# A change to a kernel

A Trainium2 kernel in raw Bass. Each change is traced through the code before it is run; then its result is given, and at the end why.

## The inputs

From the reference program:

~~~python
D_MODEL = 1024
BATCH = 1
SEQ = 1024
DEPTH = 1
DEC_BATCH = 8
DEC_SEQ = 8
PAST_LEN = 1024
PAGE_SIZE = 128
D_MIX = D_MODEL
H_DIFF = 4
QK_HEAD_DIM = D_MIX // 16
V_HEAD_DIM = 2 * QK_HEAD_DIM
DIFF_WIDTH = H_DIFF * V_HEAD_DIM
A_GROUPS = 4
A_WIDTH = D_MIX - DIFF_WIDTH
A_GROUP_DIM = A_WIDTH // A_GROUPS
CHUNK = 128
Q_COLS = H_DIFF * 2 * QK_HEAD_DIM
K_COLS = Q_COLS
V_COLS = DIFF_WIDTH
IN_COLS = Q_COLS + K_COLS + V_COLS + 2 * A_WIDTH
D_FF = 11 * D_MODEL // 4
CONV_W = 3
REL_BUCKETS = 32
REL_MAX_EXACT = REL_BUCKETS // 2
REL_MAX_DIST = 128
Q_BLOCK = 128
NORM_EPS = 1e-6
SUBLN_EPS = 1e-5
NEG_INF = -1e30
kernel_name = "hymba_diffattn_chunkmlp_convffn_step"
_drawn_inputs = setup_inputs
def setup_inputs(seed: int = 0) -> dict:
    key = jax.random.key(seed)
    ks = jax.random.split(key, 32)
    f = jnp.float32
    n_pages = PAST_LEN // PAGE_SIZE
    n_pool = (DEC_BATCH * n_pages * 5) // 4
    def nrm(k, shape, scale=1.0):
        return jax.random.normal(k, shape, f) * scale
    def gain(k, shape):
        return 1.0 + 0.05 * jax.random.normal(k, shape, f)
    page_table = jax.random.permutation(ks[5], n_pool)[:DEC_BATCH * n_pages]
    page_table = page_table.reshape(DEC_BATCH, n_pages).astype(jnp.int32)
    return {
        "x_prompt": nrm(ks[0], (BATCH, SEQ, D_MODEL)),
        "x_sample": nrm(ks[1], (DEC_BATCH, DEC_SEQ, D_MODEL)),
        "cache_k": nrm(ks[2], (DEPTH, n_pool, PAGE_SIZE, H_DIFF, 2 * QK_HEAD_DIM)),
        "cache_v": nrm(ks[3], (DEPTH, n_pool, PAGE_SIZE, H_DIFF, V_HEAD_DIM)),
        "state_conv": nrm(ks[4], (DEPTH, DEC_BATCH, CONV_W - 1, 2 * D_FF)),
        "page_table": page_table,
        "rel_bias": nrm(ks[6], (REL_BUCKETS, H_DIFF), 0.5),
        "norm_mix_pre": gain(ks[7], (DEPTH, D_MODEL)),
        "norm_mix_post": gain(ks[8], (DEPTH, D_MODEL)),
        "norm_ffn_pre": gain(ks[9], (DEPTH, D_MODEL)),
        "norm_ffn_post": gain(ks[10], (DEPTH, D_MODEL)),
        "w_in": nrm(ks[11], (DEPTH, D_MODEL, IN_COLS), D_MODEL ** -0.5),
        "lambda_q1": nrm(ks[12], (DEPTH, QK_HEAD_DIM), 0.1),
        "lambda_k1": nrm(ks[13], (DEPTH, QK_HEAD_DIM), 0.1),
        "lambda_q2": nrm(ks[14], (DEPTH, QK_HEAD_DIM), 0.1),
        "lambda_k2": nrm(ks[15], (DEPTH, QK_HEAD_DIM), 0.1),
        "subln_gain": gain(ks[16], (DEPTH, V_HEAD_DIM)),
        "sgu_ln_gain": gain(ks[17], (DEPTH, A_WIDTH)),
        "sgu_ln_bias": nrm(ks[18], (DEPTH, A_WIDTH), 0.02),
        "w_spatial": nrm(ks[19], (DEPTH, A_GROUPS, CHUNK, CHUNK), CHUNK ** -0.5),
        "b_spatial": 1.0 + nrm(ks[20], (DEPTH, A_GROUPS, CHUNK), 0.02),
        "w_out": nrm(ks[21], (DEPTH, D_MIX, D_MODEL), D_MIX ** -0.5),
        "w_up": nrm(ks[22], (DEPTH, D_MODEL, 2 * D_FF), D_MODEL ** -0.5),
        "conv_w": nrm(ks[23], (DEPTH, CONV_W, 2 * D_FF), CONV_W ** -0.5),
        "conv_b": nrm(ks[24], (DEPTH, 2 * D_FF), 0.02),
        "w_down": nrm(ks[25], (DEPTH, D_FF, D_MODEL), D_FF ** -0.5),
    }
def setup_inputs(seed=0):
    import zlib
    import numpy as np
    out = dict(_drawn_inputs(seed))
    spreads = {}
    factors = {'lambda_q2': 64.0,
     'sgu_ln_bias': 2.993,
     'b_spatial': 15.268,
     'conv_b': 3.468,
     'lambda_q1': 4.275,
     'subln_gain': 5.384}
    for name, (base, spread) in spreads.items():
        noise = np.random.default_rng([zlib.crc32(name.encode()), seed]).standard_normal(out[name].shape)
        drawn = base * np.exp(spread * noise) if base else spread * noise
        out[name] = __import__('jax').numpy.asarray(drawn.astype(out[name].dtype))
    for name, factor in factors.items():
        out[name] = (out[name] * factor).astype(out[name].dtype)
    return out
~~~

## The kernel

This version passes the check below. Parts that the changes do not touch are left out, as marked.

~~~python
import math
from contextlib import ExitStack
import numpy as np
import concourse.bass as bass
from concourse import mybir
ALU = mybir.AluOpType
ACT = mybir.ActivationFunctionType
AX = mybir.AxisListType
F32 = mybir.dt.float32
F32R = mybir.dt.float32r
I32 = mybir.dt.int32
P = 128
D = 1024
KD = D // P
SEQ = 1024
QB = SEQ // P
NB, DS = 8, 8
# ... lines 18 to 21 left out
STEPS = SEQ // P + 1
H, DH, DV = 4, 64, 128
PAGE, NPAGE = 128, 8
FF = 2816
JF = FF // P
# ... lines 27 to 32 left out
BUCKETS, MAX_EXACT, MAX_DIST = 32, 16, 128
LINE = 3 * P - 1
def rows(s):
    return P if s < STEPS - 1 else NS
# ... lines 37 to 72 left out
def _program(ctx, nc, x_prompt, x_sample, cache_k, cache_v, state_conv, page_table, rel_bias,
# ... lines 74 to 94 left out
    ident = keep.put("ident", [P, P])
    identr = keep.put("identr", [P, P], F32R)
    gain = keep.put("gain", [P, D])
    sub_gain = keep.put("sub_gain", [P, DV])
    small = keep.put("small", [P, 256])
    neg_half = small[:, 0:1]
    ssq = small[:, 16:32]
    rstd = small[:, 32:48]
# ... lines 103 to 119 left out
    stat = keep.put("stat", [P, 128])
# ... lines 121 to 153 left out
    GC = 256
# ... lines 155 to 158 left out
    x_in = norm.put("x_in", [P, 3, D])
# ... lines 160 to 173 left out
    rel_sb = early.put("rel_sb", [BUCKETS, H])
    rel_rep = early.put("rel_rep", [BUCKETS + 1, H, P])
    lines_sb = early.put("lines_sb", [BUCKETS + 1, LINE])
    line_out = early.put("line_out", [P, H, LINE])
# ... lines 178 to 230 left out
    st_nat = prj.put("st_nat", [P, 6, P])
    cw_nat = prj.put("cw_nat", [2 * JF, 4, P])
# ... lines 233 to 235 left out
    y_acc = ffn.put("y_acc", [P, STEPS, D])
    wd_raw = ffn.put("wd_raw", [P, 2, D])
    wd_hi = ffn.put("wd_hi", [P, 2, D], F32R)
    wd_lo = ffn.put("wd_lo", [P, 2, D], F32R)
    wu_hi = ffn.put("wu_hi", [P, 2, KD, P], F32R)
    wu_lo = ffn.put("wu_lo", [P, 2, KD, P], F32R)
    stT = ffn.put("stT", [P, 48, NB, 2])
    cpT = ffn.put("cpT", [P, 2 * JF, 2])
    cw = ffn.put("cw", [P, 4, 2, JF])
# ... lines 245 to 251 left out
    PS = ctx.enter_context(nc.psum_tensor("PS", [P, 8, 512], F32))
    def sem(name):
        return ctx.enter_context(nc.semaphore(name))
    dve_step, pool_step = sem("dve_step"), sem("pool_step")
    steps = {id(dve_step): 0, id(pool_step): 0}
    def own_step(eng, step):
        steps[id(step)] += 1
# ... lines 259 to 264 stand in the diff
    nrm_ready = sem("nrm_ready")
    xt_ready = sem("xt_ready")
    xt_hi_ready = sem("xt_hi_ready")
    xt_lo_ready = sem("xt_lo_ready")
    w_loaded = [sem(f"w_loaded{i}") for i in range(2)]
    w_hi_ready = sem("w_hi_ready")
    w_lo_ready = sem("w_lo_ready")
# ... lines 272 to 291 left out
    setup_loaded = sem("setup_loaded")
    rep_ready = sem("rep_ready")
    line_ready = sem("line_ready")
    line_taken = sem("line_taken")
# ... lines 296 to 313 left out
    y_out = [y_prompt[0, P * s:P * (s + 1), :] for s in range(STEPS - 1)] + [y_sample.rearrange("b t d -> (b t) d")]
    x_tiles = [x_prompt[0, P * s:P * (s + 1), :] for s in range(STEPS - 1)] + \
# ... lines 316 to 326 left out
    for g, (kind, half) in enumerate(GROUPS):
# ... lines 328 to 357 left out
    NSTEP = H * QB
    OB = 4
# ... lines 360 to 414 left out
    ynrm_ready = sem("ynrm_ready")
# ... lines 416 to 419 left out
    st_turned = sem("st_turned")
    st_taken = sem("st_taken")
# ... lines 422 to 430 left out
    wd_lo_ready = sem("wd_lo_ready")
# ... lines 432 to 438 left out
    silu_ready = sem("silu_ready")
    prod_ready = sem("prod_ready")
    g_hi_ready = sem("g_hi_ready")
# ... lines 442 to 447 stand in the diff
    y_stored = sem("y_stored")
    OUT_BASE = 16 * len(GROUPS)
    UP_BASE = OUT_BASE
# ... lines 451 to 474 left out
        return 4 + ring.index((kind, n)) % 2
    Y_BANK = [4, 6]
    TURN_BANK = [0, 3, 1, 2]
# ... lines 478 to 483 stand in the diff
    YJ = 2 * STEPS
    block = ctx.enter_context(nc.Block())
    def iterations(eng, body):
        body(0, True, False)
        with eng.Fori(1, NIT - 1) as i:
            body(i, False, False)
        body(NIT - 1, False, True)
    def load_smp_bias(eng):
        eng.wait_ge(line_stored, 16)
        eng.wait_ge(sbias_zero, 1)
        for b2 in range(2):
            for h in range(H):
                for m in range(2):
                    r = 32 * h + 16 * b2 + 8 * m
                    base = h * P * LINE + P - 1
                    eng.dma_start(smp_bias[r:r + 8, 0:P], bass.AP(toeplitz, base, [[LINE - 1, 8], [1, P]])).then_inc(sbias_loaded, 16)
                    c = P + DS * (6 + b2)
                    eng.dma_start(smp_bias[r:r + 8, c:c + DS],
                                  bass.AP(toeplitz, base + P, [[LINE - 1, 8], [1, DS]])).then_inc(sbias_loaded, 16)
    def state_rows(states, q, n):
        return states[0].rearrange("b r (j c) -> j (b r) c", c=P)[8 * q:8 * q + n]
    def load_w(sp, p):
        kind, half = GROUPS[p // 2]
# ... lines 507 to 537 stand in the diff
            if s == 4:
                for p in range(2, 4):
                    sp.wait_ge(w_lo_ready, p - 1)
                    load_w(sp, p)
            if s == 5:
                sp.dma_start(ws_nat[:], w_spatial[0].rearrange("g t s -> t g s")).then_inc(gate_loaded, 16)
                sp.wait_ge(bd_zero, 1)
                for b in range(NB):
                    o = slice(DS * b, DS * (b + 1))
# ... lines 547 to 550 left out
        for p in range(4, 2 * len(GROUPS)):
            sp.wait_ge(w_lo_ready, p - 1)
            load_w(sp, p)
# ... lines 554 to 559 left out
        skewed = bass.AP(toeplitz, P - 1, [[LINE - 1, P], [P * LINE, H], [1, 2 * P]])
# ... lines 561 to 584 left out
        sp.wait_ge(w_lo_ready, 2 * len(GROUPS))
        load_keys(0)
        v_jobs = [n for n, job in enumerate(jobs) if job[0] == "v"]
        for i, n in enumerate(v_jobs):
            kind, g, half, f, s = jobs[n]
            if half == 1:
                sp.wait_ge(*took[n])
                sp.dma_start(v_out[s], v_all[0:rows(s), s, :]).then_inc(rows_stored, 16)
# ... lines 593 to 601 left out
        sp.wait_ge(score_ready, 2 * QB * (H - 1))
# ... lines 603 to 610 left out
        sp.dma_start(gain_post[:], norm_mix_post[0:1, :].to_broadcast([P, D])).then_inc(gain_loaded, 16)
        sp.dma_start(gain2[:], norm_ffn_pre[0:1, :].to_broadcast([P, D])).then_inc(gain_loaded, 16)
        sp.wait_ge(o_ready, NSTEP)
        for t in range(STEPS + 1):
            if t < STEPS:
# ... lines 616 to 619 left out
                sp.dma_start(x_res[0:rows(t), t % 2, :], x_tiles[TILES[t]]).then_inc(xres_loaded[t % 2], 16)
            if t == 1:
                sp.wait_ge(pv_ready, NB)
                for q in range(6):
                    n = min(8, 2 * JF - 8 * q)
                    sp.dma_start(st_nat[0:16 * n, q, :], state_rows(state_conv, q, n)).then_inc(st_loaded, 16)
                for w in range(3):
                    sp.dma_start(cw_nat[:, w, :], conv_w[0, w].rearrange("(j c) -> j c", c=P)).then_inc(cw_loaded, 16)
                sp.dma_start(cw_nat[:, 3, :], conv_b[0].rearrange("(j c) -> j c", c=P)).then_inc(cw_loaded, 16)
            if t >= 1:
                sp.wait_ge(xmid_ready, t)
                sp.dma_start(y_out[TILES[t - 1]], x_mid[0:rows(t - 1), (t - 1) % 2, :]).then_inc(xmid_stored[(t - 1) % 2], 16)
# ... lines 632 to 635 left out
        sp.wait_ge(xt_lo_ready, 2 * STEPS + 2 * STEPS)
        for i in range(2):
            sp.wait_ge(xmid_stored[i], 16 * ((STEPS + 1 - i) // 2))
        sp.dma_start(gain[:], norm_ffn_post[0:1, :].to_broadcast([P, D])).then_inc(gain_loaded, 16)
        def load_ffn(i, first, last):
# ... lines 641 to 644 left out
                sp.dma_start(wu_raw[:, t % 2], src).then_inc(w_loaded[t % 2], 16)
            for e in range(2):
                if not first:
# ... lines 648 to 661 stand in the diff
            kind, g, half, f, c = jobs[n]
            act.wait_ge(job_ready, n + 1)
            if kind == "va":
                nc.scalar.activation(va[0:rows(c), c, GC * half:GC * half + GC], PS[0:rows(c), bank_of[n], 0:GC],
# ... lines 666 to 672 left out
            else:
                if c >= 2:
                    act.wait_ge(krow_stored[c % 2], 16 * (c // 2))
                nc.scalar.copy(k_rows[0:rows(c), c % 2, :], PS[0:rows(c), bank_of[n], :]).then_inc(act_took, 1)
                act.wait_ge(act_took, took[n][1])
                act.dma_start(k_out[c], k_rows[0:rows(c), c % 2, :]).then_inc(krow_stored[c % 2], 16)
        def xt_hi(s):
            for h in range(2):
# ... lines 681 to 697 stand in the diff
                act_split_w(act, 1)
            if s == 4:
                act.wait_ge(line_taken, H)
                act.dma_start(bass.AP(toeplitz, 0, [[LINE, P], [P * LINE, H], [1, LINE]]), line_out[:]).then_inc(line_stored, 16)
        xt_hi(STEPS - 1)
        act.wait_ge(ws_turned, 1)
        nc.scalar.copy(wsT[:], PS[:, 2, :].rearrange("p (g t) -> p g t", g=AG)).then_inc(ws_taken, 1)
        act.wait_ge(ws_turned, 2)
        nc.scalar.copy(wbT[:], PS[0:NS, 3, 0:AG * NS].rearrange("p (g t) -> p g t", g=AG)).then_inc(ws_taken, 1)
# ... lines 707 to 711 left out
        for n, (kind, g, half, f, c) in enumerate(jobs):
            if g > split - 1 and g + 1 < len(GROUPS) and g + 1 > split:
                split = g + 1
                act_split_w(act, split)
# ... lines 716 to 718 left out
        nc.scalar.copy(bias_hi[:], bias_raw[:]).then_inc(bias_hi_ready, 1)
        last_q_took = max(took[n][1] for n, job in enumerate(jobs) if job[0] == "q")
        act.wait_ge(dve_took, last_q_took)
        nc.scalar.copy(sq[:], qT[:, :, 0:NS]).then_inc(sqk_ready, 1)
        nc.scalar.copy(sk[:], kT[:, :, 0:NS]).then_inc(sqk_ready, 1)
        def take_keys(n):
# ... lines 725 to 729 left out
            nc.scalar.copy(kt[:, u % 2, :, P * p:P * p + P], src).then_inc(kt_ready[0], 1)
# ... lines 731 to 740 left out
        def take_turned(i):
            for t in range(turns(i)):
# ... lines 743 to 747 left out
                nc.scalar.copy(at_sb[:, i % 2, w], PS[:, ring_bank("turn", at_turn), 0:w.stop - w.start]).then_inc(at_taken, 1)
# ... lines 749 to 754 left out
        def take_out(g):
            act.wait_ge(ot_ready, g + 1)
            c0 = NS + P * (min(width(OB * g), width(OB * g + OB - 1)) - 1)
            bank = ring_bank("out", g) if g < NSTEP // OB - 1 else 0
            nc.scalar.copy(res[:, g * OB // QB, c0:c0 + P * OB], PS[:, bank, :]).then_inc(ot_taken, 1)
# ... lines 760 to 890 left out
        def ffn_act(i, first, last):
            def split(t, ahead):
# ... lines 893 to 896 left out
                nc.scalar.copy(wu_hi[:, (t + ahead) % 2], wu_raw[:, (t + ahead) % 2]).then_inc(wu_hi_ready, 1)
# ... lines 898 to 901 left out
            for t in range(3 if last else 4):
# ... lines 903 to 907 left out
                nc.scalar.copy(h[:].rearrange("p (c t) -> p c t", c=3), PS[:, 3 * half:3 * half + 3, 0:CW]).then_inc(h_ready, 1)
                nc.scalar.copy(hsw[:, half, e, :, 2:], PS[:, 3 * half, 0:NS].rearrange("p (b q) -> p b q", b=NB)).then_inc(hs_ready, 1)
# ... lines 910 to 916 left out
                if not (last and t >= 2):
# ... lines 918 to 921 left out
                else:
                    act.wait_ge(prod_ready, 2 * i + e + 1)
                    if not first:
                        act.wait_ge(down_ready, YJ * i)
                    nc.scalar.copy(g_hi[:, e, :], conv[:, 1, :]).then_inc(g_hi_ready, 1)
                    if t == 1:
                        for k in range(2):
                            act.wait_ge(wd_loaded[k], 16 * i + 16)
                            nc.scalar.copy(wd_hi[:, k, :], wd_raw[:, k, :]).then_inc(wd_hi_ready, 1)
        iterations(act, ffn_act)
        def last_up(c):
            act.wait_ge(up_ready, 4 * NIT + c)
            if c == 0:
                act.wait_ge(tap_ready, 4 * NIT - 2)
            nc.scalar.copy(h_sb[1][:, CHUNKS[c]], PS[:, 3 + c, 0:CW]).then_inc(h_ready, 1)
            if c == 0:
                nc.scalar.copy(hsw[:, 1, 1, :, 2:], PS[:, 3, 0:NS].rearrange("p (b q) -> p b q", b=NB)).then_inc(hs_ready, 1)
                act.wait_ge(g_lo_ready, 2 * NIT - 1)
            act.wait_ge(h_ready, 4 * NIT + c)
            nc.scalar.activation(conv[:, 1, KEPT[c]], h_sb[1][:, KEPT[c]], ACT.Identity, bias=cwi[:, 3, 1, 1:2],
                                 scale=cwi[:, 2, 1, 1:2]).then_inc(conv_ready, 1)
        def last_hi(c):
            act.wait_ge(prod_ready, 2 * NIT + c)
# ... lines 945 to 950 stand in the diff
        last_up(2)
        last_hi(1)
        last_hi(2)
        for t, s in enumerate(LAST_TILES):
            r = rows(s)
            act.wait_ge(ybank_free, YJ * (NIT - 1) + 2 * t + 4)
            if t == 0:
                act.wait_ge(prod_ready, 2 * NIT + 2)
# ... lines 959 to 969 stand in the diff
        pool.wait_ge(const_ready, 1)
        nc.gpsimd.affine_select(out=ident[:], in_=ident[:], compare_op=ALU.not_equal, fill=1.0, base=0,
                                pattern=[[-1, P]], channel_multiplier=1).then_inc(const_ready, 1)
# ... lines 973 to 978 left out
        nc.gpsimd.tensor_copy(identr[:], ident[:]).then_inc(const_ready, 1)
        def root(src, dst, i, n, scale, eps, done_sem):
            nc.gpsimd.tensor_scalar(mean_sq[0:n, i:i + 1], src, scale, eps, ALU.mult, ALU.add).then_inc(pool_step, 1)
            own_step(pool, pool_step)
            nc.gpsimd.tensor_tensor(dst, mean_sq[0:n, i:i + 1], neg_half[0:n], ALU.pow).then_inc(done_sem, 1)
        for s in range(STEPS):
            r = rows(s)
            pool.wait_ge(ssq_ready, s + 1)
            root(ssq[0:r, s:s + 1], rstd[0:r, s:s + 1], s, r, 1.0 / D, EPS, rstd_ready)
# ... lines 988 to 990 left out
        for i, w in enumerate((wsT, wbT)):
# ... lines 992 to 995 left out
        for s in range(STEPS):
            r = rows(s)
# ... lines 998 to 1002 left out
            nc.gpsimd.tensor_tensor(va[0:r, s, :], va[0:r, s, :], ln_b[0:r, :], ALU.add).then_inc(vn_ready, 1)
# ... lines 1004 to 1012 left out
        for i in range(NSTEP):
            c = slice(i % 4, i % 4 + 1)
            pool.wait_ge(osq_ready, i + 1)
            nc.gpsimd.tensor_scalar(o_mean[:, c], o_ssq[:, c], 1.0 / DV, SUBLN_EPS, ALU.mult, ALU.add).then_inc(pool_step, 1)
            own_step(pool, pool_step)
            nc.gpsimd.tensor_tensor(o_rstd[:, c], o_mean[:, c], neg_half, ALU.pow).then_inc(pool_step, 1)
# ... lines 1019 to 1023 left out
        def root2(src, mean, dst, t, src_sem, n, done_sem):
            r, c = rows(t), slice(t, t + 1)
            pool.wait_ge(src_sem, n)
            nc.gpsimd.tensor_scalar(mean[0:r, c], src[0:r, c], 1.0 / D, EPS, ALU.mult, ALU.add).then_inc(pool_step, 1)
            own_step(pool, pool_step)
            nc.gpsimd.tensor_tensor(dst[0:r, c], mean[0:r, c], neg_half[0:r], ALU.pow).then_inc(done_sem, 1)
        for t in range(STEPS):
            root2(ssq2, mean_sq2, rstd2, t, yssq_ready, t + 1, yrstd_ready)
            root2(ssq3, mean_sq3, rstd3, t, ssq_ready, STEPS + t + 1, rstd_ready)
            if t == 0:
                for g in range(2):
                    pool.wait_ge(smean_ready, g + 1)
                    c = slice(4 * g, 4 * g + 4)
                    nc.gpsimd.tensor_tensor(s_rstd[:, c], s_mean[:, c], neg_half.to_broadcast([P, 4]), ALU.pow).then_inc(srstd_ready, 1)
        pool.wait_ge(xt_lo_ready, 2 * STEPS + 2 * STEPS)
        for i in range(2):
            pool.wait_ge(xmid_stored[i], 16 * ((STEPS + 1 - i) // 2))
        nc.gpsimd.memset(y_acc[:], 0.0).then_inc(yacc_zero, 1)
        pool.wait_ge(st_taken, 2)
        pool.wait_ge(cw_taken, 1)
        def ffn_pool(i, first, last):
# ... lines 1045 to 1049 left out
            for half in range(2):
                nc.gpsimd.tensor_copy(hsw[:, half, :, :, 0:2], stT[:, bass.ds(JF * half + 2 * i, 2)]).then_inc(hsp_ready, 1)
        def keep_states(i):
            for half in range(2):
                nc.gpsimd.tensor_copy(stT[:, bass.ds(JF * half + 2 * i, 2)], hsw[:, half, :, :, DS:]).then_inc(cs_kept, 1)
                nc.gpsimd.tensor_copy(cpT[:, bass.ds(JF * half + 2 * i, 2)], cpw[:, half]).then_inc(cs_kept, 1)
            pool.wait_ge(cs_kept, 4 * i + 4)
        iterations(pool, ffn_pool)
        pool.wait_ge(tap_ready, 4 * NIT + 2)
        pool.wait_ge(hs_ready, 4 * NIT)
        keep_states(NIT - 1)
        def add_out(t):
            s = LAST_TILES[t]
# ... lines 1063 to 1094 stand in the diff
                dve.wait_ge(xt_hi_ready, 2 * s + h + 1)
# ... lines 1096 to 1101 stand in the diff
            if s >= 2:
# ... lines 1103 to 1115 stand in the diff
        dve.wait_ge(lam_exp_ready, 1)
        nc.vector.tensor_scalar(lam_dif, lam_exp[:, 1:2], LAM_INIT, None, ALU.subtract).then_inc(lam_step, 1)
        dve.wait_ge(lam_step, 4)
        nc.vector.tensor_tensor(neg_lam, lam_dif, lam_exp[:, 0:1], ALU.subtract).then_inc(lam_ready, 1)
        split = 1
        def layer_stats(s):
            r = rows(s)
# ... lines 1123 to 1126 left out
        def center(s):
            r = rows(s)
# ... lines 1129 to 1131 left out
        for n, (kind, g, half, f, c) in enumerate(jobs):
            if g > split - 1 and g + 1 < len(GROUPS) and g + 1 > split:
                split = g + 1
                dve_split_w(dve, split)
# ... lines 1136 to 1151 left out
            elif kind == "gate":
# ... lines 1153 to 1161 left out
                nc.vector.tensor_tensor(g_sum[:, s % 2, :, 0:w], ps, b_of, ALU.add).then_inc(dve_took, 1)
# ... lines 1163 to 1396 left out
        def ffn_dve(i, first, last):
# ... lines 1398 to 1406 left out
            for t in range(3 if last else 4):
# ... lines 1408 to 1419 left out
                nc.vector.scalar_tensor_tensor(smp_c, hsw[:, half, e, :, 1:DS + 1], w1, smp_c, ALU.mult, ALU.add).then_inc(tap1_ready, 1)
                dve.wait_ge(tap1_ready, 3 * u + 3)
                nc.vector.scalar_tensor_tensor(smp_c, hsw[:, half, e, :, 0:DS], w0, smp_c, ALU.mult, ALU.add).then_inc(stap_ready, 1)
                some_adds(t, 1)
                dve.wait_ge(stap_ready, u + 1)
                nc.vector.scalar_tensor_tensor(conv[:, half, NS + 2:], h[:, NS:NTOK - 2], w0, conv[:, half, NS + 2:],
                                               ALU.mult, ALU.add).then_inc(tap_ready, 1)
# ... lines 1427 to 1430 left out
                if half == 1:
# ... lines 1432 to 1437 left out
                    if t == 1:
                        for k in range(2):
                            dve.wait_ge(wd_hi_ready, 2 * i + k + 1)
                            nc.vector.tensor_tensor(wd_lo[:, k, :], wd_raw[:, k, :], wd_hi[:, k, :].bitcast(F32), ALU.subtract).then_inc(wd_lo_ready, 1)
        dve.wait_ge(xt_lo_ready, 2 * STEPS + 2 * STEPS)
        dve.wait_ge(st_taken, 2)
        dve.wait_ge(cw_taken, 1)
        for bank in (6, 7):
            nc.vector.memset(PS[:, bank, :], 0.0).then_inc(ybank_free, 1)
        dve.wait_ge(yacc_zero, 1)
        iterations(dve, ffn_dve)
        def last_taps(c):
# ... lines 1450 to 1453 left out
            dve.wait_ge(conv_ready, 4 * NIT + c)
            a = max(n, NS + 1)
            nc.vector.scalar_tensor_tensor(g[:, a:m], h[:, a - 1:m - 1], w1, g[:, a:m], ALU.mult, ALU.add).then_inc(tap1_ready, 1)
            if c == 0:
                dve.wait_ge(hs_ready, 4 * NIT)
                smp_c = g[:, 0:NS].rearrange("p (b q) -> p b q", b=NB)
                nc.vector.scalar_tensor_tensor(smp_c, hsw[:, 1, 1, :, 1:DS + 1], w1, smp_c, ALU.mult, ALU.add).then_inc(tap1_ready, 1)
# ... lines 1461 to 1463 left out
            if c == 0:
                nc.vector.scalar_tensor_tensor(smp_c, hsw[:, 1, 1, :, 0:DS], w0, smp_c, ALU.mult, ALU.add).then_inc(stap_ready, 1)
            a = max(n, NS + 2)
            nc.vector.scalar_tensor_tensor(g[:, a:m], h[:, a - 2:m - 2], w0, g[:, a:m], ALU.mult, ALU.add).then_inc(tap_ready, 1)
        def last_prod(c):
            dve.wait_ge(silu_ready, 2 * NIT)
            dve.wait_ge(stap_ready, 4 * NIT)
            dve.wait_ge(tap_ready, 4 * NIT + c)
            nc.vector.tensor_tensor(conv[:, 1, KEPT[c]], conv[:, 0, KEPT[c]], conv[:, 1, KEPT[c]], ALU.mult).then_inc(prod_ready, 1)
        def last_lo(c):
            dve.wait_ge(g_hi_ready, 2 * NIT + c)
# ... lines 1475 to 1484 left out
        dve.wait_ge(gain_loaded, 64)
        def last_add(t, half):
            s = LAST_TILES[t]
            r, n = rows(s), 2 * t + half
# ... lines 1489 to 1517 stand in the diff
            if kind == "krow":
                if c == 0:
                    pe.wait_ge(dve_took, last_k_took)
                for h in range(H):
                    mm = nc.tensor.transpose(PS[0:rows(c), bank_of[n], P * h:P * h + P], kT[:, h, cols(c)], ident[:])
            elif kind == "gate":
                if c == 0:
                    pe.wait_ge(ws_cut, 2)
                pe.wait_ge(vn_ready, c + 1)
                r, w = rows(c), wsT if c < STEPS - 1 else wbT
                for a in range(AG):
                    mm = nc.tensor.matmul(PS[:, bank_of[n], P * a:P * a + r], va[0:r, c, P * a:P * a + P], w[:, a, :],
                                          start=True, stop=True)
            else:
                if kind in ("va", "v"):
                    out, stat, mov = PS[:, bank_of[n], 0:GC], wide(c), slice(0, GC)
                    pairs = [(a[:, k, stat], w[:, g % 2, k, :]) for k in range(KD)
                             for a, w in ((act_hi, w_hi), (act_hi, w_lo), (act_lo, w_hi))]
                else:
                    out = PS[:, bank_of[n], 0:CW]
# ... lines 1538 to 1546 stand in the diff
                j = 2 * s + h
                if j >= 4:
                    pe.wait_ge(xt_lo_ready, j - 3)
                for k in range(4):
                    mm = nc.tensor.transpose(PS[:, j % 4, P * k:P * k + rows(s)],
                                             x_nrm[0:rows(s), s % 2, P * (4 * h + k):P * (4 * h + k + 1)],
# ... lines 1553 to 1562 stand in the diff
        pe.wait_ge(xt_lo_ready, 2 * STEPS - 2)
        for i, (w, n) in enumerate(((ws_nat, P), (ws_bd, NS))):
            for g in range(AG):
                mm = nc.tensor.transpose(PS[0:n, 2 + i, n * g:n * g + n], w[:, g, :], ident[0:n, 0:n])
            mm.then_inc(ws_turned, 1)
        pe.wait_ge(xt_lo_ready, 2 * STEPS)
        project(STEPS - 1)
        for n in range(STEPS, len(jobs)):
            if n == STEPS + 1:
                pe.wait_ge(ws_taken, 2)
            project(n)
        for q in took[-8:]:
            pe.wait_ge(*q)
        def scores(i):
# ... lines 1577 to 1588 left out
            qs = slice(NS + P * (n - 1), NS + P * n)
# ... lines 1590 to 1626 left out
        def turn_out(g):
            pe.wait_ge(onrm_ready, OB * (g + 1))
            if g < NSTEP // OB - 1:
                pe.wait_ge(*ring_free("out", g))
                bank = ring_bank("out", g)
            else:
                bank = 0
# ... lines 1634 to 1740 left out
        for t in range(STEPS):
            if t >= 1:
                pe.wait_ge(act_ready, t + 2)
            if t >= 2:
                pe.wait_ge(ynrm_ready, t - 1)
# ... lines 1746 to 1764 left out
        pe.wait_ge(ynrm_ready, STEPS - 1)
        pe.wait_ge(st_loaded, 16 * 6)
        for q in range(6):
            n = min(8, 2 * JF - 8 * q)
            mm = nc.tensor.transpose(PS[:, 6 + q // 4, P * (q % 4):P * (q % 4) + 16 * n], st_nat[0:16 * n, q, :], ident[0:16 * n, 0:16 * n])
            if q in (3, 5):
                mm.then_inc(st_turned, 1)
        pe.wait_ge(cw_loaded, 16 * 4)
        for w in range(4):
            mm = nc.tensor.transpose(PS[:, 7, CW_AT + 2 * JF * w:CW_AT + 2 * JF * (w + 1)], cw_nat[:, w, :], ident[0:2 * JF, 0:2 * JF])
        mm.then_inc(cw_turned, 1)
        def up_chunk(half, c):
            parts = [(a, b, k) for k in range(KD) for a, b in ((wu_hi, act_hi), (wu_hi, act_lo), (wu_lo, act_hi))]
            for j, (a, b, k) in enumerate(parts):
# ... lines 1779 to 1783 left out
        pe.wait_ge(xt_lo_ready, 2 * STEPS + 2 * (STEPS - 1))
# ... lines 1785 to 1787 left out
        pe.wait_ge(xt_lo_ready, 2 * STEPS + 2 * STEPS)
        def ffn_pe(i, first, last):
            for t in range(4):
# ... lines 1791 to 1793 left out
                if first and t == 1:
                    pe.wait_ge(st_taken, 2)
                    pe.wait_ge(cw_taken, 1)
                pe.wait_ge(wu_lo_ready, 4 * i + t + 1)
# ... lines 1798 to 1808 stand in the diff
            for n in range(YJ):
                t, half = n // 2, n % 2
                pe.wait_ge(ybank_free, YJ * i + n + 1)
                parts = [(g, w, e) for e in range(2) for g, w in ((g_hi, wd_hi), (g_hi, wd_lo), (g_lo, wd_hi))]
                for j, (g, w, e) in enumerate(parts):
                    mm = nc.tensor.matmul(PS[:, 6 + half, :], g[:, e, wide(t)], w[:, e, 512 * half:512 * half + 512],
                                          start=(j == 0), stop=(j == len(parts) - 1))
                mm.then_inc(down_ready, 1)
        iterations(pe, ffn_pe)
        pe.wait_ge(wd_lo_ready, 2 * NIT)
# ... lines 1819 to 1825 stand in the diff
                pe.wait_ge(h_ready, 4 * NIT + 2)
            for half in range(2):
                if t >= 4:
                    pe.wait_ge(ybank_free, YJ * (NIT - 1) + 2 + 2 * (t - 4) + half + 1)
                parts = [(g, w, e) for e in range(2) for g, w in ((g_hi, wd_hi), (g_hi, wd_lo), (g_lo, wd_hi))]
                for j, (g, w, e) in enumerate(parts):
                    mm = nc.tensor.matmul(PS[:, LAST_BANK[t % 4] + half, :], g[:, e, wide(s)], w[:, e, 512 * half:512 * half + 512],
                                          start=(j == 0), stop=(j == len(parts) - 1))
# ... lines 1834 to 1845 stand in the diff
        "lambda_q1", "lambda_k1", "lambda_q2", "lambda_k2", "subln_gain", "sgu_ln_gain", "sgu_ln_bias",
        "w_spatial", "b_spatial", "w_out", "w_up", "conv_w", "conv_b", "w_down"]
_OUTS = [(1, SEQ, D), (NB, DS, D), (1, 1, SEQ, H, 2 * DH), (1, 1, SEQ, H, DV), (1, 1, 2, 2 * FF),
         (1, NB, DS, H, 2 * DH), (1, NB, DS, H, DV), (1, NB, 2, 2 * FF), (1, NB, DS, AW)]
def kernel(**inputs):
# ... lines 1851 to 1857 left out
    given["lines"] = bucket_lines()
# ... lines 1859 to 1862 left out
    for i, shape in enumerate(_OUTS):
# ... lines 1864 to 1867 left out
~~~

## The check

Each version is built for the chip and then run in the instruction-level simulator with its race detector on. The run must end, and the outputs must be finite and agree with the reference within bounds. A version can fail by a data race, a semaphore race, a deadlock, NaN or inf, wrong values, a read of memory that it has not written, or a refusal by the build. The simulator fills memory that was never written with NaN and refuses most reads of bytes that still belong to an earlier tile.

## Change 1, to the kernel above

~~~diff
--- before.py
+++ after.py
@@ -259,6 +259,7 @@
         eng.wait_ge(step, steps[id(step)])
     x_loaded = [sem(f"x_loaded{i}") for i in range(3)]
     gain_loaded = sem("gain_loaded")
+    line_loaded = sem("line_loaded")
     const_ready = sem("const_ready")
     ssq_ready = sem("ssq_ready")
     rstd_ready = sem("rstd_ready")
@@ -442,6 +443,8 @@
     g_lo_ready = sem("g_lo_ready")
     down_ready = sem("down_ready")
     ybank_free = sem("ybank_free")
+    xlast_loaded = sem("xlast_loaded")
+    ylast_stored = sem("ylast_stored")
     cs_kept = sem("cs_kept")
     cs_stored = sem("cs_stored")
     fout_ready = sem("fout_ready")
@@ -478,6 +481,8 @@
     CW_AT = 192
     LAST_TILES = [STEPS - 1] + list(range(STEPS - 1))
     LAST_BANK = [0, 6, 2, 4]
+    STATES_FIRST, STATES_LAST = (0, 1, 3, 4), (2, 5)
+    x_last = wd_raw[:, 0, :]
     def last_chunk(s):
         return (wide(s).stop - 1) // CW
     NIT = JF // 2
@@ -507,31 +512,31 @@
         c0 = W_COL[kind] + GC * half
         src = w_in[0, 512 * (p % 2):512 * (p % 2 + 1), c0:c0 + GC].rearrange("(k p) c -> p k c", p=P)
         sp.dma_start(w_raw[:, p % 2], src).then_inc(w_loaded[p % 2], 16)
-    def act_split_w(act, g):
-        for p in (2 * g, 2 * g + 1):
+    def act_split_w(act, g, halves=(0, 1)):
+        for p in [2 * g + a for a in halves]:
             act.wait_ge(w_loaded[p % 2], 16 * (p // 2 + 1))
             if g >= 2:
                 act.wait_ge(job_ready, first_of[g - 1])
             nc.scalar.copy(w_hi[:, g % 2, 4 * (p % 2):4 * (p % 2) + 4, :], w_raw[:, p % 2]).then_inc(w_hi_ready, 1)
-    def dve_split_w(dve, g):
-        for p in (2 * g, 2 * g + 1):
+    def dve_split_w(dve, g, halves=(0, 1)):
+        for p in [2 * g + a for a in halves]:
             ks = slice(4 * (p % 2), 4 * (p % 2) + 4)
             dve.wait_ge(w_hi_ready, p + 1)
             nc.vector.tensor_tensor(w_lo[:, g % 2, ks, :], w_raw[:, p % 2], w_hi[:, g % 2, ks, :].bitcast(F32),
                                     ALU.subtract).then_inc(w_lo_ready, 1)
     @block.sync
     def _(sp):
+        sp.dma_start(lines_sb[:], lines[:, :]).then_inc(line_loaded, 16)
         for s in range(STEPS):
             if s >= 3:
                 sp.wait_ge(nrm_ready, s - 2)
-            sp.dma_start(x_in[0:rows(s), s % 3, :], x_tiles[s]).then_inc(x_loaded[s % 3], 16)
+            if s >= 1:
+                sp.dma_start(x_in[0:rows(s), s % 3, :], x_tiles[s]).then_inc(x_loaded[s % 3], 16)
             if s == 0:
+                load_w(sp, 0)
                 sp.dma_start(gain[:], norm_mix_pre[0:1, :].to_broadcast([P, D])).then_inc(gain_loaded, 16)
+                load_w(sp, 1)
             if s == 2:
-                for p in range(2):
-                    load_w(sp, p)
-                sp.dma_start(rel_sb[:], rel_bias[:, :]).then_inc(setup_loaded, 16)
-                sp.dma_start(lines_sb[:], lines[:, :]).then_inc(setup_loaded, 16)
                 for i, lam in enumerate((lambda_q1, lambda_q2, lambda_k1, lambda_k2)):
                     sp.dma_start(lam_in[:, i, :], lam[0:1, :].to_broadcast([P, DH])).then_inc(setup_loaded, 16)
                 sp.dma_start(sub_gain[:], subln_gain[0:1, :].to_broadcast([P, DV])).then_inc(setup_loaded, 16)
@@ -648,14 +653,21 @@
                     sp.wait_ge(wd_lo_ready, 2 * i + e - 1)
                 sp.dma_start(wd_raw[:, e, :], w_down[0, bass.ds(2 * P * i + P * e, P), :]).then_inc(wd_loaded[e], 16)
         iterations(sp, load_ffn)
-        for q in range(6):
-            sp.wait_ge(st_taken, 2 + q + 1)
+        def store_states(j, q):
+            sp.wait_ge(st_taken, 2 + j + 1)
             n = min(8, 2 * JF - 8 * q)
             sp.dma_start(state_rows(conv_sample, q, n), st_nat[0:16 * n, q, :]).then_inc(cs_stored, 16)
+        sp.wait_ge(wd_lo_ready, 2 * NIT)
+        sp.dma_start(x_last, y_out[STEPS - 2]).then_inc(xlast_loaded, 16)
+        for j, q in enumerate(STATES_FIRST):
+            store_states(j, q)
+        for j, q in enumerate(STATES_LAST):
+            store_states(4 + j, q)
         sp.wait_ge(st_taken, 2 + 7)
         sp.dma_start(conv_prompt[0, 0].rearrange("r (j c) -> j r c", c=P), cw_nat[:, 0:2, :]).then_inc(cs_stored, 16)
         sp.wait_ge(cs_stored, 16 * (6 + 1))
-        sp.wait_ge(y_stored, 16 * STEPS)
+        sp.wait_ge(y_stored, 16 * (STEPS - 1))
+        sp.wait_ge(ylast_stored, 16 * 2)
     @block.scalar
     def _(act):
         def take_job(n):
@@ -681,17 +693,22 @@
                 act.wait_ge(xt_ready, 2 * s + h + 1)
                 src = PS[:, (2 * s + h) % 4, :].rearrange("p (k t) -> p k t", k=4)[:, :, 0:rows(s)]
                 nc.scalar.copy(act_hi[:, 4 * h:4 * h + 4, cols(s)], src).then_inc(xt_hi_ready, 1)
+        act.dma_start(x_in[:, 0, :], x_tiles[0]).then_inc(x_loaded[0], 16)
+        act.dma_start(rel_sb[:], rel_bias[:, :]).then_inc(line_loaded, 16)
         act.wait_ge(const_ready, 3)
+        nc.scalar.activation(stat[:, 104:105], neg_half, ACT.Square)
         for s in range(STEPS):
             act.wait_ge(x_loaded[s % 3], 16 * (s // 3 + 1))
             if s >= 1:
                 act.wait_ge(ssq_ready, s)
             nc.scalar.activation(junk[0:rows(s), :], x_in[0:rows(s), s % 3, :], ACT.Square,
                                  accum_out=ssq[0:rows(s), s:s + 1]).then_inc(ssq_ready, 1)
-            if s >= 1:
+            if s >= 2:
                 xt_hi(s - 1)
             if s == 0:
-                act_split_w(act, 0)
+                act_split_w(act, 0, (0,))
+                xt_hi(0)
+                act_split_w(act, 0, (1,))
             if s >= 3:
                 take_job(s - 3)
             if s == 7:
@@ -945,6 +962,9 @@
             if c == 0:
                 act.wait_ge(down_ready, YJ * (NIT - 1))
             nc.scalar.copy(g_hi[:, 1, KEPT[c]], conv[:, 1, KEPT[c]]).then_inc(g_hi_ready, 1)
+        for j, q in enumerate(STATES_FIRST):
+            act.wait_ge(st_turned, 2 + 4)
+            nc.scalar.copy(st_nat[:, q, :], PS[:, 6, P * j:P * j + P]).then_inc(st_taken, 1)
         last_up(0)
         last_up(1)
         last_hi(0)
@@ -959,11 +979,16 @@
             if t >= 1:
                 act.wait_ge(ssq_ready, 2 * STEPS + t)
             nc.scalar.activation(conv[0:r, 0, 0:D], y_acc[0:r, s, :], ACT.Square, accum_out=ssq[0:r, s:s + 1]).then_inc(ssq_ready, 1)
+        for j, q in enumerate(STATES_LAST):
+            n = min(8, 2 * JF - 8 * q)
+            act.wait_ge(st_turned, 2 + 6)
+            nc.scalar.copy(st_nat[0:16 * n, q, :], PS[0:16 * n, 2, P * j:P * j + P]).then_inc(st_taken, 1)
         act.wait_ge(st_turned, 2 + 7)
-        for q in range(6):
-            n = min(8, 2 * JF - 8 * q)
-            nc.scalar.copy(st_nat[0:16 * n, q, :], PS[0:16 * n, 2 + q // 4, P * (q % 4):P * (q % 4) + P]).then_inc(st_taken, 1)
-        nc.scalar.copy(cw_nat[:, 0:2, :], PS[0:2 * JF, 3, 2 * P:4 * P].rearrange("p (r c) -> p r c", r=2)).then_inc(st_taken, 1)
+        nc.scalar.copy(cw_nat[:, 0:2, :], PS[0:2 * JF, 3, 0:2 * P].rearrange("p (r c) -> p r c", r=2)).then_inc(st_taken, 1)
+        for half in range(2):
+            act.wait_ge(fout_ready, half + 1)
+            act.dma_start(y_out[STEPS - 2][:, 512 * half:512 * half + 512],
+                          y_acc[:, STEPS - 2, 512 * half:512 * half + 512]).then_inc(ylast_stored, 16)
     @block.gpsimd
     def _(pool):
         nc.gpsimd.memset(ident[:], 0.0).then_inc(const_ready, 1)
@@ -1063,32 +1088,32 @@
             pool.wait_ge(ynrm_ready, STEPS + t + 1)
             pool.dma_start(y_out[s], y_acc[0:rows(s), s, :], accum_op=ALU.add).then_inc(y_stored, 16)
         for t, s in enumerate(LAST_TILES):
-            if t >= 1:
-                add_out(t - 1)
+            if t >= 2:
+                add_out(t - 2)
             r, c = rows(s), slice(s, s + 1)
             pool.wait_ge(ssq_ready, 2 * STEPS + t + 1)
             nc.gpsimd.tensor_scalar(mean_sq[0:r, c], ssq[0:r, c], 1.0 / D, EPS, ALU.mult, ALU.add).then_inc(pool_step, 1)
             own_step(pool, pool_step)
             nc.gpsimd.tensor_tensor(rstd[0:r, c], mean_sq[0:r, c], neg_half[0:r], ALU.pow).then_inc(rstd_ready, 1)
-        add_out(STEPS - 1)
+        add_out(STEPS - 2)
     @block.vector
     def _(dve):
-        dve.wait_ge(gain_loaded, 16)
         def bias_tables():
             nc.vector.memset(rel_rep[:], 1.0).then_inc(rep_ready, 1)
-            dve.wait_ge(setup_loaded, 16 * 7)
+            dve.wait_ge(line_loaded, 16 * 2)
             dve.wait_ge(rep_ready, 1)
             for h in range(H):
                 nc.vector.tensor_copy(rel_rep[0:BUCKETS, h, :], rel_sb[:, h:h + 1].to_broadcast([BUCKETS, P])).then_inc(rep_ready, 1)
+        def lam_tables():
+            dve.wait_ge(setup_loaded, 16 * 5)
             nc.vector.tensor_tensor(lam_prod[:], lam_in[:, 0:2, :], lam_in[:, 2:4, :], ALU.mult).then_inc(lam_step, 1)
             nc.vector.tensor_scalar(sub_gain[:], sub_gain[:], 1.0 - LAM_INIT, None, ALU.mult).then_inc(lam_step, 1)
             dve.wait_ge(lam_step, 2)
             dve.wait_ge(const_ready, 3)
             nc.vector.tensor_reduce(lam_sum, lam_prod[:], AX.X, ALU.add).then_inc(lam_step, 1)
-        def take_lines():
-            for h in range(H):
-                dve.wait_ge(line_ready, h + 1)
-                nc.vector.tensor_copy(line_out[:, h, :], PS[:, 4 + h, 0:LINE]).then_inc(line_taken, 1)
+        def take_line(h):
+            dve.wait_ge(line_ready, h + 1)
+            nc.vector.tensor_copy(line_out[:, h, :], PS[:, 4 + h, 0:LINE]).then_inc(line_taken, 1)
         def xt_lo(s):
             for h in range(2):
                 src = PS[:, (2 * s + h) % 4, :].rearrange("p (k t) -> p k t", k=4)[:, :, 0:rows(s)]
@@ -1096,6 +1121,9 @@
                 nc.vector.tensor_tensor(act_lo[:, 4 * h:4 * h + 4, cols(s)], src,
                                         act_hi[:, 4 * h:4 * h + 4, cols(s)].bitcast(F32),
                                         ALU.subtract).then_inc(xt_lo_ready, 1)
+        bias_tables()
+        take_line(0)
+        dve.wait_ge(gain_loaded, 16)
         for s in range(STEPS):
             r = rows(s)
             dve.wait_ge(rstd_ready, s + 1)
@@ -1103,13 +1131,18 @@
                 dve.wait_ge(xt_ready, 2 * (s - 1))
             nc.vector.scalar_tensor_tensor(x_nrm[0:r, s % 2, :], x_in[0:r, s % 3, :], rstd[0:r, s:s + 1],
                                            gain[0:r, :], ALU.mult, ALU.mult).then_inc(nrm_ready, 1)
-            if s >= 1:
+            if s >= 2:
                 xt_lo(s - 1)
             if s == 0:
-                bias_tables()
-                dve_split_w(dve, 0)
+                take_line(1)
+                dve_split_w(dve, 0, (0,))
+                xt_lo(0)
+                dve_split_w(dve, 0, (1,))
             if s == 1:
-                take_lines()
+                take_line(2)
+                take_line(3)
+            if s == 2:
+                lam_tables()
             if s == 8:
                 dve_split_w(dve, 1)
         xt_lo(STEPS - 1)
@@ -1489,29 +1522,38 @@
             dve.wait_ge(down_ready, YJ * (NIT - 1) + n + 1)
             dst = y_acc[0:r, s, 512 * half:512 * half + 512]
             nc.vector.tensor_tensor(dst, dst, PS[0:r, LAST_BANK[t % 4] + half, :], ALU.add).then_inc(ybank_free, 1)
-        def final_norm(t):
+        def final_norm(t, cs=slice(0, D)):
             s = LAST_TILES[t]
             r = rows(s)
             dve.wait_ge(rstd_ready, 2 * STEPS + t + 1)
-            nc.vector.scalar_tensor_tensor(y_acc[0:r, s, :], y_acc[0:r, s, :], rstd[0:r, s:s + 1], gain[0:r, :],
+            nc.vector.scalar_tensor_tensor(y_acc[0:r, s, cs], y_acc[0:r, s, cs], rstd[0:r, s:s + 1], gain[0:r, cs],
                                            ALU.mult, ALU.mult).then_inc(ynrm_ready, 1)
         for t in range(STEPS):
             last_add(t, 0)
-            if t >= 1:
-                final_norm(t - 1)
+            if t >= 2:
+                final_norm(t - 2)
             last_add(t, 1)
-        final_norm(STEPS - 1)
+        final_norm(STEPS - 2)
+        dve.wait_ge(xlast_loaded, 16)
+        for half in range(2):
+            cs = slice(512 * half, 512 * half + 512)
+            final_norm(STEPS - 1, cs)
+            dve.wait_ge(ynrm_ready, 2 * STEPS + half)
+            nc.vector.tensor_tensor(y_acc[:, STEPS - 2, cs], y_acc[:, STEPS - 2, cs], x_last[:, cs], ALU.add).then_inc(fout_ready, 1)
     @block.tensor
     def _(pe):
         pe.wait_ge(const_ready, 4)
-        def bias_lines():
-            for h in range(H):
+        def bias_lines(heads):
+            pe.wait_ge(line_loaded, 16 * 2)
+            for h in heads:
                 pe.wait_ge(rep_ready, h + 2)
                 nc.tensor.matmul(PS[:, 4 + h, 0:LINE], rel_rep[:, h, :], lines_sb[:], start=True, stop=True).then_inc(line_ready, 1)
         def project(n):
             kind, g, half, f, c = jobs[n]
             if n == first_of[g]:
-                pe.wait_ge(w_lo_ready, 2 * g + 2)
+                pe.wait_ge(w_lo_ready, 2 * g + 2 if g else 1)
+            if n < 4:
+                pe.wait_ge(line_taken, n + 1)
             before = [m for m in range(n) if bank_of[m] == bank_of[n]]
             if before:
                 pe.wait_ge(*took[before[-1]])
@@ -1538,9 +1580,12 @@
                     pairs = [(w[:, g % 2, k, P * f:P * f + P], a[:, k, CHUNKS[c]]) for k in range(KD)
                              for w, a in ((w_hi, act_hi), (w_hi, act_lo), (w_lo, act_hi))]
                 for i, (lhs, rhs) in enumerate(pairs):
+                    if n == 0 and i == len(pairs) // 2:
+                        pe.wait_ge(w_lo_ready, 2)
                     mm = nc.tensor.matmul(out, lhs, rhs, start=(i == 0), stop=(i == len(pairs) - 1))
             mm.then_inc(job_ready, 1)
         pe.wait_ge(pad_zero, 2)
+        bias_lines(range(H))
         for s in range(STEPS):
             pe.wait_ge(nrm_ready, s + 1)
             for h in range(2):
@@ -1553,10 +1598,9 @@
                                              ident[0:rows(s), 0:rows(s)])
                 mm.then_inc(xt_ready, 1)
             if s == 0:
-                bias_lines()
-            if s == 1:
-                pe.wait_ge(line_taken, H)
-            if s >= 1:
+                pe.wait_ge(xt_lo_ready, 2)
+                project(0)
+            if s >= 2:
                 pe.wait_ge(xt_lo_ready, 2 * s)
                 project(s - 1)
         pe.wait_ge(gate_loaded, 16 * (4 + NB))
@@ -1798,11 +1842,20 @@
                 if not first or t >= 2:
                     pe.wait_ge(h_ready, 4 * i + t - 1)
                     pe.wait_ge(hs_ready, 4 * i + t - 1)
+                if last and t == 3:
+                    pe.wait_ge(cs_kept, 4 * (NIT - 1))
+                    pe.wait_ge(ybank_free, YJ * (NIT - 1) + 2)
+                    for j, q in enumerate(STATES_FIRST):
+                        turn_states(q, 6, j)
                 for c in range(1 if first and t == 0 else 3):
                     mm = up_chunk(half, c)
                     if last and t == 3 and c < 2:
                         mm.then_inc(up_ready, 1)
                 mm.then_inc(up_ready, 1)
+        def turn_states(q, bank, j):
+            n = min(8, 2 * JF - 8 * q)
+            nc.tensor.transpose(PS[0:16 * n, bank, P * j:P * j + P],
+                                stT[:, 8 * q:8 * q + n].rearrange("p j b r -> p (j b r)"), ident[:]).then_inc(st_turned, 1)
         def down_share(i):
             pe.wait_ge(g_lo_ready, 2 * i + 2)
             pe.wait_ge(wd_lo_ready, 2 * i + 2)
@@ -1819,7 +1872,7 @@
         for t, s in enumerate(LAST_TILES):
             pe.wait_ge(g_lo_ready, 2 * NIT + last_chunk(s))
             if t == 1:
-                pe.wait_ge(ybank_free, YJ * (NIT - 1) + 2)
+                pe.wait_ge(st_taken, 2 + 4)
             if t == 2:
                 pe.wait_ge(hs_ready, 4 * NIT)
             if t == 3:
@@ -1834,12 +1887,10 @@
                 mm.then_inc(down_ready, 1)
         pe.wait_ge(cs_kept, 4 * NIT)
         pe.wait_ge(ybank_free, YJ * (NIT - 1) + 2 + 2 * STEPS - 4)
-        for q in range(6):
-            n = min(8, 2 * JF - 8 * q)
-            nc.tensor.transpose(PS[0:16 * n, 2 + q // 4, P * (q % 4):P * (q % 4) + P],
-                                stT[:, 8 * q:8 * q + n].rearrange("p j b r -> p (j b r)"), ident[:]).then_inc(st_turned, 1)
+        for j, q in enumerate(STATES_LAST):
+            turn_states(q, 2, j)
         for r in range(2):
-            mm = nc.tensor.transpose(PS[0:2 * JF, 3, P * (r + 2):P * (r + 3)], cpT[:, :, r], ident[:])
+            mm = nc.tensor.transpose(PS[0:2 * JF, 3, P * r:P * (r + 1)], cpT[:, :, r], ident[:])
         mm.then_inc(st_turned, 1)
 _INS = ["x_prompt", "x_sample", "cache_k", "cache_v", "state_conv", "page_table", "rel_bias",
         "norm_mix_pre", "norm_mix_post", "norm_ffn_pre", "norm_ffn_post", "w_in",
~~~

### Trace

1. Hunks in order.
- Adds `line_loaded`, `xlast_loaded`, `ylast_stored`.
- Adds `STATES_FIRST`, `STATES_LAST`; `x_last` aliases `wd_raw[:, 0, :]`.
- `act_split_w`/`dve_split_w` take halves.
- SP start: `lines_sb` first, `x_in` tile 0 left to ACT, `load_w` 0/1 early, two `setup_loaded` loads gone.
- SP tail: `x_last` load, states in two lots, new final waits.
- ACT start: two DMAs, a Square into `stat[:, 104:105]`, `xt_hi(0)` between the weight halves.
- ACT tail: copies from banks 6, 2, 3; two output stores.
- Pool: `add_out` lags by two, last tile dropped.
- DVE start: bias first, lines taken singly, `lam_tables` at s=2.
- DVE tail: `final_norm` lags by two, last tile in halves plus `x_last`.
- PE: `bias_lines` first, `project(0)` at s=0, state turns inside the last up pass.

2. Start DMAs. `line_loaded` gets 16 from SP (`lines_sb`) and 16 from ACT (`rel_sb`). DVE and PE both wait for 32, the full sum, so no partial count can satisfy them; the Trainium skill's page on DMA says only the full count means the data landed. `x_loaded[0]` gets ACT's 16. SP's next load of slot 0 (s=3) waits `nrm_ready` 1, which follows Square and normalisation of tile 0, hence the first 16. One increment in flight at a time, so no mixing.

3. `setup_loaded`: the remaining loads are four lambdas and `sub_gain`, 5, and the wait is `16 * 5`. `lam_step` still reaches 2, then 3, then later 4. `gain_loaded` 16 is waited for after `take_line(0)`, before the first use of `gain`.

4. Can the new start cycle? DVE: memset `rel_rep` (rep_ready 1), copies to 5, `take_line(0)` waits `line_ready` 1. PE: `const_ready` 4, `pad_zero` 2, `line_loaded` 32, then `rep_ready` 2..5 and four matmuls into banks 4..7. Does `pad_zero` come from DVE after `take_line(0)`? The DVE start is printed whole and has no such increment, so it does not come from DVE there. DVE then normalises tile 0 after `rstd_ready` 1, which needs only ACT's Square and Pool. PE turns tile 0 into banks 0 and 1, then waits `xt_lo_ready` 2. ACT: split half 0 (w_loaded[0] 16), `xt_hi(0)`, split half 1. DVE: `take_line(1)`, split half 0, `xt_lo(0)`, split half 1. SP issues both weight loads unconditionally. No cycle.

5. `project(0)`: waits `w_lo_ready` 1 and `line_taken` 1. The pairs run with k outermost, 3 per k, 24 in all; `len(pairs) // 2` is 12, which is k=4. Half p%2=0 fills k 0..3, half 1 fills k 4..7, so the inner wait for 2 stands exactly at the first use of half 1. `w_lo` half 1 implies `w_hi` half 1. The activations needed are those of the old code's wait, `xt_lo_ready` 2.

6. Later trips. s=1: no `xt_hi`, `xt_lo` or project, all three done at s=0. s=2: `xt_hi(1)`, `xt_lo(1)`, wait 4, `project(1)`. DVE at s=2 waits `xt_ready` 2, given before `project(0)`. Middle, s=5: wait 10, `project(4)`. s=8: `project(7)`, then `project(8)` after the loop. Every job appears once. Job n<4 waits `line_taken` n+1, which frees bank 4+n; `bank_of` is in left-out lines, so that it gives 4+n for n<4 is not printed. Lines 2 and 3 are taken by DVE at s=1, before PE needs them at s=3 and s=4.

7. `stat[:, 104:105]` is one SBUF column, and `neg_half` is behind the unchanged `const_ready` 3. Whether column 104 is named elsewhere is not printed. Later ACT increments follow this write in ACT's strict FIFO.

8. Which states are final early? JF=22, NIT=11. `keep_states(i)` writes j = 2i, 2i+1 and 22+2i, 23+2i. The last, i=10, writes 20, 21, 42, 43. q=2 holds 16..23 and q=5 holds 40..43; q=0, 1, 3, 4 hold 0..15 and 24..39. PE's wait `cs_kept` 40 covers i up to 9, and Pool waits after each set of four. Pool's last set touches none of the early columns.

9. Does PE's wait `ybank_free` 18*10+2 = 182 before up pass t=3 lock up? It needs all adds of share 9. ACT's `g_hi` write in the else branch waits `down_ready` 18*i, and share n=17 needs `ybank_free` 18*9+18=180. With e=t//2, DVE's low part for e=0 comes within its t=1 trip, so at least 16 of the 18 adds precede that. At most two remain; the exact place of the last adds is left out. Nothing printed makes DVE need up pass 3 inside its three trips.

10. ACT's early copies stand after `iterations(act, ...)` and wait `st_turned` 6; PE's turns depend on Pool and DVE, not on ACT's later work. Bank 6 holds 4*128 = 512 columns. Its reuse by tile t=1 waits `st_taken` 6, all four copies. Bank 7 is free by the same 182. Up pass 3 uses banks 3..5, so there is no collision with ACT's reads.

11. `st_nat` is now written before the last matmuls. Its original loads are consumed by `st_turned` 2. Whether its arena bytes meet a live ffn buffer depends on left-out lines; none printed shows it.

12. Late states: PE waits `ybank_free` 182+14, adds of tiles 0..6. Tile 6 used banks 2 and 3, tile 8 uses 0 and 1. q=2 and q=5 go to bank 2, the convolution state to bank 3 columns 0..255. `st_turned` reaches 8, then 9, matching `2 + 6` and `2 + 7`. ACT reads bank 2 only after both writes. `st_taken` runs 3..9 in the order SP stores: four, two, then `2 + 7`.

13. `x_last`: SP waits `wd_lo_ready` 22, so DVE and (through `wd_hi`) ACT are done with `wd_raw`. The DRAM rows of tile 7 were stored as `x_mid`, and SP waited `xmid_stored` 80 and 64 earlier. LAST_TILES[8] is 7 = STEPS-2, so the tile matches.

14. Tail counts. Norms 0..7 take `ynrm_ready` from 9 to 17; the halves make 18 and 19, and the waits are `2 * STEPS + half`, 18 and 19. The in-place add is thus ordered. ACT's stores wait `fout_ready` 1 and 2, after `xlast_loaded`, so the DRAM write follows SP's read. Pool adds 0..6 in the loop and 7 after: eight, matching `16 * (STEPS - 1)`; `ylast_stored` is 32. At t=8 Pool waits for norm 6, which DVE issues between its two adds of tile 8 and which needs only `rstd` 7, already given. No cycle.

15. Weighing: no count or order printed fails. The riskiest new access is PE's write of states into bank 6 before the last up pass, closed by `pe.wait_ge(ybank_free, YJ * (NIT - 1) + 2)` in front and `pe.wait_ge(st_taken, 2 + 4)` behind. The residue is `bank_of`, the arena of `st_nat` and the placing of the last adds. A pass is forecast.

Verdict before the run: it passes the check (chance of passing: 84 in 100).

### Result

The version passed the check. It also gave the right result on a Trainium2 chip.

## Why change 1 passed

A near version failed with a semaphore race:

~~~text
SemaphoreRace: Activation (I-3578) increments semaphore 245:y_stored from 128 to 144 and is not ordered after Pool (I-11400)'s wait for it >= 128, which can be met by Pool (I-4106) (incremented it to 16), Pool (I-4112) (incremented it to 32), Pool (I-4118) (incremented it to 48), Pool (I-4124) (incremented it to 64), Pool (I-4130) (incremented it to 80), Pool (I-4136) (incremented it to 96), Pool (I-4142) (incremented it to 112), Pool (I-4148) (incremented it to 128) and also by Pool (I-4112) (incremented it to 32), Pool (I-4118) (incremented it to 48), Pool (I-4124) (incremented it to 64), Pool (I-4130) (incremented it to 80), Pool (I-4136) (incremented it to 96), Pool (I-4142) (incremented [cut]
~~~

From that version to this one:

~~~diff
--- before.py
+++ after.py
@@ -445,4 +445,5 @@
     ybank_free = sem("ybank_free")
     xlast_loaded = sem("xlast_loaded")
+    ylast_stored = sem("ylast_stored")
     cs_kept = sem("cs_kept")
     cs_stored = sem("cs_stored")
@@ -666,5 +667,6 @@
         sp.dma_start(conv_prompt[0, 0].rearrange("r (j c) -> j r c", c=P), cw_nat[:, 0:2, :]).then_inc(cs_stored, 16)
         sp.wait_ge(cs_stored, 16 * (6 + 1))
-        sp.wait_ge(y_stored, 16 * (STEPS + 1))
+        sp.wait_ge(y_stored, 16 * (STEPS - 1))
+        sp.wait_ge(ylast_stored, 16 * 2)
     @block.scalar
     def _(act):
@@ -987,5 +989,5 @@
             act.wait_ge(fout_ready, half + 1)
             act.dma_start(y_out[STEPS - 2][:, 512 * half:512 * half + 512],
-                          y_acc[:, STEPS - 2, 512 * half:512 * half + 512]).then_inc(y_stored, 16)
+                          y_acc[:, STEPS - 2, 512 * half:512 * half + 512]).then_inc(ylast_stored, 16)
     @block.gpsimd
     def _(pool):
~~~

The place that could most easily have broken is the completion count of the output stores, because two queues, Pool's and ACT's, now make the final stores to `y_out`. Pool issues eight accumulating stores, `add_out(0)` to `add_out(7)`, on `y_stored`: 8 × 16 = 128. ACT issues two half-tile stores on `ylast_stored`: 32. SP waits for exactly these, `16 * (STEPS - 1)` and `16 * 2`, so each full count has a single possible set of increments.

The near version put ACT's stores on `y_stored` and had SP wait for 160. That total was right, yet the message reports that ACT's increment "from 128 to 144" is not ordered after Pool's wait for 128. Nothing printed makes ACT's stores follow Pool's last one, so a 128 could likely include an ACT store in place of a Pool store; the list of alternatives is cut before it shows this. The Pool wait itself, I-11400, is in no printed line.

The rule comes from the message, and the DMA page of the Trainium skill agrees: DMAs in flight that share a semaphore can fill each other's count. `.then_inc(ylast_stored, 16)` on ACT's store removes the mix. ACT's two stores share one semaphore safely, since only the final 32 is waited for.

The trace in hindsight. The forecast was right. Step 14 came closest to the deciding point: it counted eight Pool stores against `16 * (STEPS - 1)` and 32 on `ylast_stored`. It checked totals only and never asked what would happen if both queues fed one semaphore, though step 2 asked that of `x_loaded`. Recounted: 182 = 18 × 10 + 2, `st_taken` 3 to 9, `ynrm_ready` 17, 18, 19. Steps 6, 7, 9 and 11 rested on left-out lines: `bank_of`, the use of column 104, the place of the last adds, the bytes of `st_nat`. The pass shows that none of these doubts failed in the simulator; the chip run gave the right result.

To carry over. When a change moves some of a queue's DMAs to another queue, check for each semaphore wait that only one set of increments can reach its value, and not just that the final total adds up.
